# Two-layer transformer encoder over 512 tokens with split-precision matrix products

A Trainium2 kernel in Tile, and a series of changes to it. Each change is traced through the code, then its result is given.

The kernel keeps the residual stream transposed in `hT` and runs two layers: the first joins grouped-query and latent attention, the second uses windowed attention with a position bias, and each is followed by a squared-ReLU block. The operands of the large matmuls are split into a float32r high part and a remainder; `chunk` streams weights through `wp` on SP and splits them on ACT and DVE, and each call of `mm3` accumulates three products into a bank on TensorE. Large tiles live in thirty 4 KiB slots of the pool `big`, which the Python list `free` hands out first in, first out. `weave` interleaves the steps of an attention generator with those of a projection generator, and this fixes the order of the code. Semaphores and slot waits follow from that code order: a tile gets its slot at its first write and keeps it until its last access.

## The inputs

The reference program's inputs, by name, type and shape:

~~~text
x: float32 [1, 512, 1024]
norm_mix: float32 [2, 1024]
ev_w_in: float32 [1, 1024, 1440]
ev_a_q_norm: float32 [1, 64]
ev_a_k_norm: float32 [1, 64]
ev_b_q_norm: float32 [1, 384]
ev_b_w_uq: float32 [1, 384, 768]
ev_b_kv_norm: float32 [1, 256]
ev_b_w_ukv: float32 [1, 256, 1024]
ev_w_out: float32 [1, 1024, 1024]
od_w_qkv: float32 [1, 1024, 3072]
od_rpb: float32 [1, 16, 15, 31]
od_w_out: float32 [1, 1024, 1024]
norm_ffn: float32 [2, 1024]
ffn_w_up: float32 [2, 1024, 4096]
ffn_w_down: float32 [2, 4096, 1024]
final_norm: float32 [1024]
~~~

## The kernel

This version passes the check below.

~~~python
import math
from contextlib import ExitStack
import concourse.bass as bass
import concourse.tile as tile
from concourse import mybir
from concourse._compat import with_exitstack
F32 = mybir.dt.float32
F32R = mybir.dt.float32r
I32 = mybir.dt.int32
AF = mybir.ActivationFunctionType
ALU = mybir.AluOpType
AX = mybir.AxisListType
PSUM = bass.MemoryType.PSUM
S = 512
D = 1024
P = 128
KD = D // P
FF = 4 * D
EPS = 1e-6
NEG = -1e30
NSLOT = 30
ROWS = 8
COLS = 64
C_ID, C_I1, C_I2, C_ROPE = 0, 128, 178, 182
N_CST = C_ROPE + 4 * S
def f32(ap):
    return ap.bitcast(F32)
@with_exitstack
def encoder_kernel(ctx: ExitStack, tc: tile.TileContext, ins, out, dbg=None):
    nc = tc.nc
    PE, ACT, DVE, POOL, SP = nc.tensor, nc.scalar, nc.vector, nc.gpsimd, nc.sync
    big = ctx.enter_context(tc.tile_pool(name="big", bufs=1))
    wp = ctx.enter_context(tc.tile_pool(name="wp", bufs=3))
    scp = ctx.enter_context(tc.tile_pool(name="scp", bufs=5))
    pp = ctx.enter_context(tc.tile_pool(name="pp", bufs=4))
    tp = ctx.enter_context(tc.tile_pool(name="tp", bufs=6))
    ps = ctx.enter_context(tc.tile_pool(name="ps", bufs=1, space=PSUM))
    dr = ctx.enter_context(tc.tile_pool(name="dr", bufs=1, space=bass.MemoryType.DRAM))
    free = list(range(NSLOT))
    def take(n=1):
        assert len(free) >= n, "out of slots"
        got = [free.pop(0) for _ in range(n)]
        return got
    def give(*slots):
        free.extend(slots)
    cnt = [0]
    def nm(s):
        cnt[0] += 1
        return f"{s}_{cnt[0]}"
    class Slot:
        def __init__(self, dt=F32R):
            self.i = take()[0]
            self.t = big.tile([P, 1024], dt, tag=f"a{self.i}", name=nm("a"))
        def pair(self):
            return self.t.rearrange("p (a b) -> p a b", a=2)
        def free(self):
            give(self.i)
    def bank(tag, bufs):
        return ps.tile([P, 512], F32, tag=tag, bufs=bufs, name=nm(tag))
    def mmb():
        return bank("mm", 4)
    def sbk():
        return bank("s", 1)
    def stb():
        return bank("t", 2)
    def ob():
        return bank("o", 1)
    def scratch(dt=F32):
        return scp.tile([P, 512], dt, tag="sc", name=nm("sc"))
    def tiny(n, dt=F32):
        return tp.tile([P, n], dt, tag=f"ti{n}", name=nm("ti"))
    def keep(shape, dt, name):
        return big.tile(shape, dt, tag=name, name=name)
    cst = keep([P, C_ROPE], F32, "cst")
    ident = cst[:, C_ID : C_ID + P]
    hT = keep([P, KD, S], F32, "hT")
    gT = keep([P, 48], F32, "gT")
    ones = keep([P, P], F32, "ones")
    SP.dma_start(cst, ins["cst"][:, 0:C_ROPE])
    gs = Slot(F32)
    ACT.dma_start(gs.t[0:16, 0:P], ins["norm_mix"].rearrange("l (k p) -> (l k) p", p=P))
    xq = [Slot(F32) for _ in range(4)]
    xv = ins["x"].rearrange("b (j p) d -> (b p) j d", p=P)
    for q in range(4):
        (SP, ACT)[q % 2].dma_start(xq[q].t.rearrange("p (j d) -> p j d", j=4), xv[:, :, 256 * q : 256 * q + 256])
    POOL.memset(ones, 1.0)
    zeros = keep([P, 1], F32, "zeros")
    POOL.memset(zeros, 0.0)
    ACT.dma_start(gs.t[32:48, 0:P], ins["norm_ffn"].rearrange("l (k p) -> (l k) p", p=P))
    ACT.dma_start(gs.t[48:56, 0:P], ins["final_norm"].rearrange("(k p) -> k p", p=P))
    ACT.dma_start(gs.t[56:59, 0:P], ins["ev_b_q_norm"].rearrange("l (k p) -> (l k) p", p=P))
    ACT.dma_start(gs.t[59:61, 0:P], ins["ev_b_kv_norm"].rearrange("l (k p) -> (l k) p", p=P))
    for half in range(2):
        ACT.dma_start(gs.t[61:62, 64 * half : 64 * half + 64], ins["ev_a_q_norm"])
        ACT.dma_start(gs.t[62:63, 64 * half : 64 * half + 64], ins["ev_a_k_norm"])
    gp = stb()
    PE.transpose(gp[:, 0:16], gs.t[0:16, 0:P], ident[0:16, 0:16])
    DVE.tensor_copy(gT[:, 0:16], gp[:, 0:16])
    def gmix(l, k):
        return gT[:, 8 * l + k : 8 * l + k + 1]
    def gffn(l, k):
        return gT[:, 16 + 8 * l + k : 17 + 8 * l + k]
    def gfin(k):
        return gT[:, 32 + k : 33 + k]
    def rsqrt(v, n):
        y = tiny(n)
        yi = y.bitcast(I32)
        DVE.tensor_scalar(yi, v.bitcast(I32), 1, None, op0=ALU.logical_shift_right)
        DVE.tensor_scalar(yi, yi, -1, 0x5F3759DF, op0=ALU.mult, op1=ALU.add)
        hv = tiny(n)
        DVE.tensor_scalar(hv, v, -0.5, 1.0, op0=ALU.mult, op1=ALU.mult)
        for _ in range(3):
            a = tiny(n)
            DVE.tensor_tensor(a, y, y, op=ALU.mult)
            DVE.tensor_tensor(a, a, hv, op=ALU.mult)
            y2 = tiny(n)
            DVE.scalar_tensor_tensor(y2, a, 1.5, y, op0=ALU.add, op1=ALU.mult)
            y = y2
        return y
    def chunk(parts, nk, ncol, heads=None):
        raw = wp.tile([P, 1024], F32, tag="raw", name=nm("raw"))
        r3 = raw[:, 0 : nk * ncol].rearrange("p (k n) -> p k n", k=nk)
        for lo, n, src in parts:
            SP.dma_start(r3[:, :, lo : lo + n], src)
        hi = wp.tile([P, 1024], F32R, tag="whi", name=nm("whi"))
        lo_ = wp.tile([P, 1024], F32R, tag="wlo", name=nm("wlo"))
        m = nk * ncol
        v = lambda t: t[:, 0:m].rearrange("p (k n) -> p k n", k=nk)
        if heads is None:
            ACT.activation(hi[:, 0:m], raw[:, 0:m], AF.Copy)
            DVE.tensor_tensor(lo_[:, 0:m], raw[:, 0:m], f32(hi[:, 0:m]), op=ALU.subtract)
        else:
            na, nb = heads
            hn = ncol // (na + nb)
            r4 = r3.rearrange("p k (h e) -> p k h e", h=hn)
            for e0, n, o in ((0, na, 0), (na, nb, hn * na)):
                z = [v(t)[:, :, o : o + hn * n].rearrange("p k (h e) -> p k h e", h=hn) for t in (hi, lo_)]
                src = r4[:, :, :, e0 : e0 + n]
                ACT.activation(z[0], src, AF.Copy)
                DVE.tensor_tensor(z[1], src, f32(z[0]), op=ALU.subtract)
        return v(hi), v(lo_)
    def rows(w, k0, nk):
        return w[k0 * P : (k0 + nk) * P, :].rearrange("(k p) n -> p k n", p=P)
    def run(gen):
        for _ in gen:
            pass
    def chain(*gens):
        for g in gens:
            yield from g
    def weave(main, steps, fill, start=0.0, done=1.0):
        n, got, fl = 0, 0, list_len(fill)
        for _ in main:
            n += 1
            want = fl[1] * min(1.0, max(0.0, (n / steps - start) / (done - start)))
            while got < want and next(fl[0], None) is not None:
                got += 1
        for _ in fl[0]:
            pass
    def list_len(fill):
        return (iter(fill[0]), fill[1])
    flip = [0]
    def group(alt):
        flip[0] ^= 1
        if alt and flip[0]:
            return [sbk(), stb(), stb(), ob()]
        return [mmb() for _ in range(4)]
    def dense(w, xk, col0, ncols, evac, kstep=2, k0=0, alt=False):
        mt = [(o, min(P, ncols - o)) for o in range(0, ncols, P)]
        banks = group(alt) if len(mt) == 4 else [mmb() for _ in mt]
        nk = len(xk)
        for kk in range(0, nk, kstep):
            n = min(kstep, nk - kk)
            hi, lo = chunk([(0, ncols, rows(w, k0 + kk, n)[:, :, col0 : col0 + ncols])], n, ncols)
            for k in range(n):
                x = xk[kk + k]
                for b, (o, m) in zip(banks, mt):
                    mm3(b[0:m, :], hi[:, k, o : o + m], lo[:, k, o : o + m], x[:, 0, :], x[:, 1, :],
                        kk + k == 0, kk + k == nk - 1)
            if kk + n < nk:
                yield 1
        for j, (b, (o, m)) in enumerate(zip(banks, mt)):
            evac(j, b[0:m, :])
        yield 1
    def mm3(o, wh, wl, xh, xl, first, last):
        PE.matmul(o, wh, xh, start=first, stop=False)
        PE.matmul(o, wh, xl, start=False, stop=False)
        PE.matmul(o, wl, xh, start=False, stop=last)
    def split_g(src, g, dst):
        ACT.activation(dst[:, 0, :], src, AF.Copy, scale=g)
        DVE.scalar_tensor_tensor(dst[:, 1, :], src, g, f32(dst[:, 0, :]), op0=ALU.mult, op1=ALU.subtract)
    def natural(ap):
        return ap.rearrange("p (c r) -> p r c", r=ROWS)
    def sumsq_acc(k, acc, nat=False):
        sq = acc if k == 0 else scratch()
        if nat:
            ACT.activation(sq.rearrange("p (r c) -> p r c", r=ROWS), natural(hT[:, k, :]), AF.Square)
        else:
            ACT.activation(sq, hT[:, k, :], AF.Square)
        if k:
            POOL.tensor_tensor(acc, acc, sq, op=ALU.add)
    def compact_r(acc):
        b = stb()
        for i in range(4):
            PE.matmul(b[:, i : i + 1], acc[:, i * P : (i + 1) * P], ones[:, 0:1], start=True, stop=True)
        v = tiny(4)
        DVE.tensor_scalar(v, b[:, 0:4], 1.0 / D, EPS, op0=ALU.mult, op1=ALU.add)
        return rsqrt(v, 4)
    def bcast_cols(col_ap, nparts, bk):
        for i in range(4):
            PE.transpose(bk[0:nparts, i * P : (i + 1) * P], col_ap(i), ident)
    X = [Slot() for _ in range(KD)]
    acc = keep([P, S], F32, "acc")
    for k in range(KD):
        b = mmb()
        for j in range(4):
            o = 256 * j + P * (k % 2)
            PE.transpose(b[:, j * P : (j + 1) * P], xq[k // 2].t[:, o : o + P], ident)
        bt = b.rearrange("p (r c) -> p c r", r=ROWS)
        x3 = X[k].t.rearrange("p (a c r) -> p a c r", a=2, r=ROWS)
        g = gmix(0, k)
        ACT.activation(x3[:, 0], bt, AF.Copy, scale=g)
        DVE.scalar_tensor_tensor(x3[:, 1], bt, g, f32(x3[:, 0]), op0=ALU.mult, op1=ALU.subtract)
        DVE.tensor_copy(hT[:, k, :].rearrange("p (c r) -> p c r", r=ROWS), bt)
        sumsq_acc(k, acc)
    for s_ in xq:
        s_.free()
    gp = stb()
    PE.transpose(gp[:, 0:31], gs.t[32:63, 0:P], ident[32:63, 32:63])
    DVE.tensor_copy(gT[:, 16:47], gp[:, 0:31])
    gs.free()
    rpA, rpB = Slot(F32), Slot(F32)
    for j, s_ in enumerate((rpA, rpB)):
        SP.dma_start(s_.t, ins["cst"][:, C_ROPE + 2 * S * j : C_ROPE + 2 * S * (j + 1)])
    (cosA, sinA), (cosB, sinB) = ((s_.t[:, 0:S], s_.t[:, S:]) for s_ in (rpA, rpB))
    XP = [s_.pair() for s_ in X]
    w_in = ins["ev_w_in"][0]
    sw16 = [q ^ 16 for q in range(32)]
    sw8 = [q ^ 8 for q in range(32)]
    def rope(src, cos, sin, mask, n=P):
        sh = scratch()
        DVE.stream_shuffle(sh[0:n, :], src[0:n, :], mask)
        c = scratch()
        POOL.tensor_tensor(c[0:n, :], src[0:n, :], cos[0:n, :], op=ALU.mult)
        DVE.tensor_tensor(sh[0:n, :], sh[0:n, :], sin[0:n, :], op=ALU.mult)
        DVE.tensor_tensor(c[0:n, :], c[0:n, :], sh[0:n, :], op=ALU.add)
        return c
    def stats_to_tok(bk, n, name):
        st = scratch()
        ACT.activation(st[0:n, :], bk[0:n, :], AF.Copy)
        tb = stb()
        for i in range(4):
            PE.transpose(tb[:, i * n : (i + 1) * n], st[0:n, i * P : (i + 1) * P], ident[0:n, 0:n])
        v = keep([P, 4 * n], F32, name)
        v3 = v.rearrange("p (i n) -> p i n", i=4)
        DVE.tensor_tensor(v3, tb[:, 0 : 4 * n].rearrange("p (i n) -> p i n", i=4),
                          r0sq.unsqueeze(2).to_broadcast([P, 4, n]), op=ALU.mult)
        DVE.tensor_scalar(v, v, 1.0, EPS, op0=ALU.mult, op1=ALU.add)
        y = rsqrt(v, 4 * n)
        DVE.tensor_tensor(v3, y.rearrange("p (i n) -> p i n", i=4),
                          r0.unsqueeze(2).to_broadcast([P, 4, n]), op=ALU.mult)
        return v3
    QA = [Slot() for _ in range(4)]
    st1 = ob()
    def stat(src, idx, total, lhs, bk, n):
        sq = scratch()
        ACT.activation(sq, src, AF.Square)
        PE.matmul(bk[0:n, :], lhs, sq, start=idx == 0, stop=idx == total - 1)
    def ind1(t):
        return cst[:, C_I1 + 10 * t : C_I1 + 10 * t + 10]
    def ind2(t):
        return cst[:, C_I2 + 2 * t : C_I2 + 2 * t + 2]
    def ev_q(t, b):
        stat(b, t, 5, ind1(t), st1, 10)
        qg = scratch()
        ACT.activation(qg, b, AF.Copy, scale=gT[:, 45:46])
        rt = rope(qg, cosA, sinA, sw16)
        q = QA[t].pair()
        for e in range(2):
            a, z = 64 * e, 64 * (1 - e)
            ACT.activation(q[a : a + 64, e, :], rt[a : a + 64, :], AF.Copy)
            DVE.tensor_tensor(q[z : z + 64, e, :], rt[a : a + 64, :], f32(q[a : a + 64, e, :]), op=ALU.subtract)
    run(dense(w_in, XP, 0, 512, ev_q))
    r0 = keep([P, 4], F32, "r0")
    r0sq = keep([P, 4], F32, "r0sq")
    DVE.tensor_copy(r0, compact_r(acc))
    DVE.tensor_tensor(r0sq, r0, r0, op=ALU.mult)
    KA = [Slot() for _ in range(2)]
    VA = Slot()
    VAv = VA.t.rearrange("p (i v e) -> p i v e", i=4, v=2)
    cqS = [Slot() for _ in range(3)]
    ckS = [Slot() for _ in range(2)]
    hold = {}
    def ev_ka(b):
        stat(b, 4, 5, ind1(4), st1, 10)
        kg = scratch()
        ACT.activation(kg, b, AF.Copy, scale=gT[:, 46:47])
        krot = rope(kg, cosA, sinA, sw16)
        rs = stats_to_tok(st1, 10, "rsA")
        sc = keep([P, 4, 8], F32, "scA")
        DVE.tensor_scalar(sc, rs[:, :, 0:8], -0.125, 1.0, op0=ALU.mult, op1=ALU.mult)
        hold["scA"] = sc
        bk = stb()
        rx = scratch()
        DVE.tensor_copy(rx.rearrange("p (i v e) -> p i v e", i=4, v=2),
                        rs[:, :, 8:10].unsqueeze(3).to_broadcast([P, 4, 2, 64]))
        bcast_cols(lambda i: rx[:, i * P : (i + 1) * P], P, bk)
        kn = scratch()
        DVE.tensor_tensor(kn, krot, bk, op=ALU.mult)
        for v in range(2):
            a, z = 64 * v, 64 * (1 - v)
            kt = KA[v].pair()
            ACT.activation(kt[a : a + 64, 0, :], kn[a : a + 64, :], AF.Copy)
            DVE.tensor_tensor(kt[a : a + 64, 1, :], kn[a : a + 64, :], f32(kt[a : a + 64, 0, :]), op=ALU.subtract)
            SP.dma_start(f32(kt[z : z + 64, :, :]), f32(kt[a : a + 64, :, :]))
    def ev_va(b):
        vs = scratch()
        ACT.activation(vs, b, AF.Copy)
        tb = stb()
        for i in range(4):
            PE.transpose(tb[:, i * P : (i + 1) * P], vs[:, i * P : (i + 1) * P], ident)
        for i in range(4):
            src = tb[:, i * P : (i + 1) * P].rearrange("p (v e) -> p v e", v=2)
            ACT.activation(VAv[:, i, :, 0:64], src, AF.Copy, scale=r0[:, i : i + 1])
            DVE.scalar_tensor_tensor(VAv[:, i, :, 64:128], src, r0[:, i : i + 1], f32(VAv[:, i, :, 0:64]),
                                     op0=ALU.mult, op1=ALU.subtract)
    def ev_cq(t, b):
        stat2(t, b)
        split_g(b, gT[:, 40 + t : 41 + t], cqS[t].pair())
    def ev_ckv(t, b):
        stat2(3 + t, b)
        split_g(b, gT[:, 43 + t : 44 + t], ckS[t].pair())
    sqs = {}
    def stat2(t, b):
        sq = Slot(F32) if t in (0, 3) else sqs["s"]
        if t in (0, 3):
            sqs["s"] = sq
            ACT.activation(sq.t[:, 0:512], b, AF.Square)
        else:
            ACT.activation(sq.t[:, 512:1024], b, AF.Square)
            POOL.tensor_tensor(sq.t[:, 0:512], sq.t[:, 0:512], sq.t[:, 512:1024], op=ALU.add)
        if t in (2, 4):
            if t == 2:
                sqs["bk"] = stb()
            PE.matmul(sqs["bk"][0:2, :], ind2(0 if t == 2 else 1), sq.t[:, 0:512], start=t == 2, stop=t == 4)
            sq.free()
    def ev_g1(j, b):
        if j == 0:
            ev_ka(b)
        elif j == 1:
            ev_va(b)
        else:
            ev_cq(j - 2, b)
    run(dense(w_in, XP, 512, 512, ev_g1))
    rpA.free()
    PTS = {}
    def attn_head(passes, scale, vlhs, pair_tile, odd):
        o = ob()
        for half in range(2):
            pth, ptl = Slot(), Slot()
            h3 = pth.t.rearrange("p (k q) -> p k q", k=4)
            l3 = ptl.t.rearrange("p (k q) -> p k q", k=4)
            for u in range(2):
                i = 2 * half + u
                s = sbk()
                pl = passes(i)
                for n, (lh, rh) in enumerate(pl):
                    PE.matmul(s, lh, rh, start=n == 0, stop=n == len(pl) - 1)
                t = tiny(4)
                p = pp.tile([P, 512], F32, tag="p", name=nm("p"))
                DVE.tensor_tensor_reduce(p, s, zeros.to_broadcast([P, S]), op0=ALU.add, op1=ALU.min, scale=scale(i),
                                         scalar=3e38, accum_out=t[:, 1:2])
                ACT.activation(p, p, AF.Exp, bias=t[:, 1:2], scale=-1.0, accum_out=t[:, 2:3])
                DVE.reciprocal(t[:, 3:4], t[:, 2:3])
                POOL.tensor_scalar(p, p, t[:, 3:4], 1.0, op0=ALU.mult, op1=ALU.mult)
                tb = stb()
                for k in range(4):
                    PE.transpose(tb[:, k * P : (k + 1) * P], p[:, k * P : (k + 1) * P], ident)
                t3 = tb.rearrange("p (k q) -> p k q", k=4)
                ACT.activation(h3[:, :, u * P : (u + 1) * P], t3, AF.Copy)
                DVE.tensor_tensor(l3[:, :, u * P : (u + 1) * P], t3, f32(h3[:, :, u * P : (u + 1) * P]),
                                  op=ALU.subtract)
                if u == 0:
                    yield 1
            for k in range(4):
                for n, m3 in enumerate((h3, l3)):
                    PE.matmul(o[:, 256 * half : 256 * half + 256], vlhs(k), m3[:, k, :],
                              start=k == 0 and n == 0, stop=k == 3 and n == 1, skip_group_check=True)
            pth.free()
            ptl.free()
            if half == 0:
                yield 1
        fold_o(o, pair_tile, odd)
        yield 1
    def fold_o(o, pair_tile, odd):
        c = scratch()
        ACT.activation(c[0:64, :], o[64:128, :], AF.Copy)
        a = 64 * odd
        DVE.tensor_tensor(pair_tile[a : a + 64, :], o[0:64, :], c[0:64, :], op=ALU.add)
    def split(src, dst):
        ACT.activation(dst[:, 0, :], src, AF.Copy)
        DVE.tensor_tensor(dst[:, 1, :], src, f32(dst[:, 0, :]), op=ALU.subtract)
    O = []
    scA = hold["scA"]
    def attnA():
        for t in range(4):
            pt = scp.tile([P, S], F32, tag="pt", bufs=1, name=nm("pt"))
            for e in range(2):
                h = 2 * t + e
                kv = h // 4
                q, k = QA[t].pair(), KA[kv].pair()
                yield from attn_head(
                    lambda i, q=q, k=k, e=e: [(q[:, e, i * P : (i + 1) * P], k[:, z, :]) for z in range(2)],
                    lambda i, h=h: scA[:, i, h : h + 1], lambda kt, kv=kv: VAv[:, kt, kv, :], pt, e)
            QA[t].free()
            if t == 1:
                KA[0].free()
            if t == 3:
                KA[1].free()
                VA.free()
            os_ = Slot()
            split(pt, os_.pair())
            O.append(os_)
    kst = Slot()
    def ev_g2(j, b):
        if j == 0:
            ev_cq(2, b)
        elif j < 3:
            ev_ckv(j - 1, b)
        else:
            kc = scratch()
            ACT.activation(kc[0:32, :], b[0:32, :], AF.Copy)
            kr = rope(kc, cosB, sinB, sw8, 32)
            bk = stb()
            bcast_cols(lambda i: r0[:, i : i + 1].to_broadcast([P, 32]), 32, bk)
            DVE.tensor_tensor(kr[0:32, :], kr[0:32, :], bk[0:32, :], op=ALU.mult)
            kp = kst.pair()
            ACT.activation(kp[0:32, 0, :], kr[0:32, :], AF.Copy)
            DVE.tensor_tensor(kp[0:32, 1, :], kr[0:32, :], f32(kp[0:32, 0, :]), op=ALU.subtract)
    def prepB():
        yield from dense(w_in, XP, 1024, 416, ev_g2)
        for s_ in X:
            s_.free()
        sB = stats_to_tok(sqs["bk"], 2, "rsB")
        scB = keep([P, 4], F32, "scB")
        DVE.tensor_scalar(scB, sB[:, :, 0], -(96.0 ** -0.5), 1.0, op0=ALU.mult, op1=ALU.mult)
        bk = stb()
        bcast_cols(lambda i: sB[:, i, 1:2].to_broadcast([P, P]), P, bk)
        skvb = Slot(F32)
        ACT.activation(skvb.t[:, 0:512], bk, AF.Copy)
        hold["sB"], hold["scB"], hold["skvb"] = sB, scB, skvb
        yield 1
    w_uq, w_ukv = ins["ev_b_w_uq"][0], ins["ev_b_w_ukv"][0]
    CQ, CK = [s_.pair() for s_ in cqS], [s_.pair() for s_ in ckS]
    def projB(g, res):
        sB, skvb = hold["sB"], hold["skvb"]
        Q = [Slot() for _ in range(4)]
        ch = [chunk([(0, 384, rows(w_uq, 0, 2)[:, :, 384 * g : 384 * g + 384])], 2, 384, (64, 32)),
              chunk([(0, 384, rows(w_uq, 2, 1)[:, :, 384 * g : 384 * g + 384])], 1, 384, (64, 32))]
        banks = [mmb() for _ in range(3)]
        for k in range(3):
            hi, lo = (z[:, k % 2, :] for z in ch[k // 2])
            for m, b in enumerate(banks):
                sl = slice(m * P, (m + 1) * P)
                mm3(b, hi[:, sl], lo[:, sl], CQ[k][:, 0, :], CQ[k][:, 1, :], k == 0, k == 2)
        yield 1
        b = banks[2]
        qc = scratch()
        ACT.activation(qc, b, AF.Copy)
        qr = rope(qc, cosB, sinB, sw8)
        stg = Slot()
        split(qr, stg.pair())
        for j in range(4):
            SP.dma_start(f32(Q[j].pair()[64:96, :, :]), f32(stg.pair()[32 * j : 32 * j + 32, :, :]))
        stg.free()
        if g == 1:
            for s_ in cqS + [rpB]:
                s_.free()
        K = [Slot() for _ in range(4)]
        for j in range(4):
            SP.dma_start(f32(K[j].pair()[64:96, :, :]), f32(kst.pair()[0:32, :, :]))
        for j in range(4):
            b, a = banks[j // 2], 64 * (j % 2)
            q = Q[j].pair()
            ACT.activation(q[0:64, 0, :], b[a : a + 64, :], AF.Copy)
            DVE.tensor_tensor(q[0:64, 1, :], b[a : a + 64, :], f32(q[0:64, 0, :]), op=ALU.subtract)
        yield 1
        hi, lo = chunk([(0, 512, rows(w_ukv, 0, 2)[:, :, 512 * g : 512 * g + 512])], 2, 512, (64, 64))
        banks = [mmb() for _ in range(2)]
        for k in range(2):
            for m, b in enumerate(banks):
                sl = slice(m * P, (m + 1) * P)
                mm3(b, hi[:, k, sl], lo[:, k, sl], CK[k][:, 0, :], CK[k][:, 1, :], k == 0, k == 1)
        yield 1
        for m in range(2):
            kn = scratch()
            DVE.tensor_tensor(kn, banks[m], skvb.t[:, 0:512], op=ALU.mult)
            for e in range(2):
                kp = K[2 * m + e].pair()
                ACT.activation(kp[0:64, 0, :], kn[64 * e : 64 * e + 64, :], AF.Copy)
                if e == 0:
                    DVE.tensor_tensor(kp[0:64, 1, :], kn[0:64, :], f32(kp[0:64, 0, :]), op=ALU.subtract)
                else:
                    hi_t = scratch(F32R)
                    ACT.activation(hi_t[64:128, :], kn[64:128, :], AF.Copy)
                    DVE.tensor_tensor(kp[0:64, 1, :], kn[64:128, :], f32(hi_t[64:128, :]), op=ALU.subtract)
        yield 1
        V = [Slot() for _ in range(2)]
        for ip in range(2):
            b = mmb()
            v = V[ip].t.rearrange("p (i h e) -> p i h e", i=2, h=4)
            for ii in range(2):
                i = 2 * ip + ii
                for k in range(2):
                    ts = slice(i * P, (i + 1) * P)
                    o = b[:, 256 * ii : 256 * ii + 256]
                    wh, wl = hi[:, k, 256:512], lo[:, k, 256:512]
                    PE.matmul(o, CK[k][:, 0, ts], wh, start=k == 0, stop=False, skip_group_check=True)
                    PE.matmul(o, CK[k][:, 0, ts], wl, start=False, stop=False, skip_group_check=True)
                    PE.matmul(o, CK[k][:, 1, ts], wh, start=False, stop=k == 1, skip_group_check=True)
                src = b[:, 256 * ii : 256 * ii + 256].rearrange("p (h e) -> p h e", h=4)
                ACT.activation(v[:, ii, :, 0:64], src, AF.Copy, scale=sB[:, i, 1:2])
                DVE.scalar_tensor_tensor(v[:, ii, :, 64:128], src, sB[:, i, 1:2], f32(v[:, ii, :, 0:64]),
                                         op0=ALU.mult, op1=ALU.subtract)
        if g == 1:
            for s_ in ckS + [kst, skvb]:
                s_.free()
        res.extend((Q, K, V))
        yield 1
    def attnB(QKV):
        Q, K, V = QKV
        vv = [s_.t.rearrange("p (i h e) -> p i h e", i=2, h=4) for s_ in V]
        for t in range(2):
            pt = scp.tile([P, S], F32, tag="pt", bufs=1, name=nm("pt"))
            for e in range(2):
                j = 2 * t + e
                q, k = Q[j].pair(), K[j].pair()
                def passes(i, q=q, k=k):
                    ts = slice(i * P, (i + 1) * P)
                    return [(q[0:96, 0, ts], k[0:96, 0, :]), (q[0:96, 1, ts], k[0:96, 0, :]),
                            (q[0:96, 0, ts], k[0:96, 1, :])]
                yield from attn_head(passes, lambda i: hold["scB"][:, i : i + 1],
                          lambda kt, j=j: vv[kt // 2][:, kt % 2, j, :], pt, e)
                Q[j].free()
                K[j].free()
            os_ = Slot()
            split(pt, os_.pair())
            O.append(os_)
        for s_ in V:
            s_.free()
    def out_proj(w, c, k0, n):
        def ev(j, b):
            m = 4 * c + j
            DVE.tensor_tensor(hT[:, m, :], hT[:, m, :], b, op=ALU.add)
        yield from dense(w, [O[k].pair() for k in range(k0, k0 + n)], 512 * c, 512, ev, k0=k0)
    w_out = ins["ev_w_out"][0]
    B0, B1 = [], []
    weave(attnA(), 32, (chain(prepB(), projB(0, B0)), 10))
    weave(attnB(B0), 16, (chain(out_proj(w_out, 0, 0, 4), projB(1, B1)), 7))
    weave(attnB(B1), 16, (out_proj(w_out, 1, 0, 6), 3))
    run(out_proj(w_out, 0, 4, 4))
    run(out_proj(w_out, 1, 6, 2))
    for s_ in O:
        s_.free()
    O.clear()
    def mlp(l, after=None):
        X = [Slot() for _ in range(KD)]
        acc = keep([P, S], F32, "acc")
        for k in range(KD):
            split_g(hT[:, k, :], gffn(l, k), X[k].pair())
            sumsq_acc(k, acc)
        xp = [s_.pair() for s_ in X]
        r2b = keep([P, S], F32, "rb")
        for stage in range(2):
            U = [Slot() for _ in range(16)]
            for c in range(4):
                def ev(j, b, c=c):
                    u = U[4 * c + j].pair()
                    t = scratch()
                    ACT.activation(t, b, AF.Relu)
                    uu = scratch()
                    POOL.tensor_tensor(uu, t, t, op=ALU.mult)
                    ACT.activation(u[:, 0, :], uu, AF.Copy)
                    DVE.tensor_tensor(u[:, 1, :], uu, f32(u[:, 0, :]), op=ALU.subtract)
                run(dense(ins["ffn_w_up"][l], xp, 2048 * stage + 512 * c, 512, ev, alt=True))
            if stage == 0:
                b = stb()
                PE.matmul(b, ones, acc, start=True, stop=True)
                v = scratch()
                DVE.tensor_scalar(v, b, 1.0 / D, EPS, op0=ALU.mult, op1=ALU.add)
                DVE.reciprocal(r2b, v)
            else:
                for s_ in X:
                    s_.free()
            up = [s_.pair() for s_ in U]
            for c in range(2):
                def ev(j, b, c=c):
                    m = 4 * c + j
                    t = scratch()
                    DVE.tensor_tensor(t, b, r2b, op=ALU.mult)
                    DVE.tensor_tensor(hT[:, m, :], hT[:, m, :], t, op=ALU.add)
                    if stage == 1 and after:
                        after(m)
                run(dense(ins["ffn_w_down"][l], up, 512 * c, 512, ev, k0=16 * stage, alt=True))
            for s_ in U:
                s_.free()
    mlp(0)
    bx = dr.tile([16, 2, P, 256], F32, name="bx")
    R = Slot(F32)
    Fi = Slot(F32)
    Fe = Slot(F32)
    rpb = ins["od_rpb"][0]
    for qr in range(8):
        SP.dma_start(R.t[16 * qr : 16 * qr + 16, 0:248],
                       rpb.rearrange("h a b -> h (a b)")[:, (7 - qr) * 31 : (7 - qr) * 31 + 248])
    POOL.memset(Fi.t[:, 0:376], NEG)
    POOL.memset(Fe.t[:, 256:512], NEG)
    rv = R.t[:, 0:248].rearrange("p (k d) -> p d k", d=31)
    POOL.tensor_copy(Fi.t[:, 0:376].rearrange("p (j k) -> p j k", k=8)[:, 15:31, :], rv[:, 7:23, :])
    POOL.tensor_copy(Fe.t[:, 0:248].rearrange("p (j k) -> p j k", k=8), rv)
    bxv = bx.rearrange("h t (c r) k -> t c r h k", r=8)
    for c in range(16):
        SP.dma_start(bxv[0, c].rearrange("r h k -> r h k"), Fi.t[:, (15 - c) * 8 : (15 - c) * 8 + 256])
        v, off = (1, (7 - c) * 8) if c < 8 else (0, (23 - c) * 8)
        SP.dma_start(bxv[1, c][:, :, 128 * v : 128 * v + 128], Fe.t[:, off : off + 128])
        SP.dma_start(bxv[1, c][:, :, 128 - 128 * v : 256 - 128 * v], Fe.t[:, 256:384])
    R.free()
    Fi.free()
    Fe.free()
    X = [Slot() for _ in range(KD)]
    acc = keep([P, S], F32, "acc")
    for k in range(KD):
        split_g(hT[:, k, :], gmix(1, k), X[k].pair())
        sumsq_acc(k, acc)
    XP = [s_.pair() for s_ in X]
    w_qkv = ins["od_w_qkv"][0]
    def rows_r1():
        r1 = keep([P, 4], F32, "r1")
        DVE.tensor_copy(r1, compact_r(acc))
        bk = stb()
        bcast_cols(lambda i: r1[:, i : i + 1].to_broadcast([P, P]), P, bk)
        rb = keep([P, S], F32, "rb")
        ACT.activation(rb, bk, AF.Copy)
        hold["r1"], hold["rb"] = r1, rb
    def projC(g, res):
        Q = [Slot() for _ in range(2)]
        QE = [scp.tile([P, 2, P], F32R, tag="qe", bufs=4, name=nm("qe")) for _ in range(2)]
        K = [Slot() for _ in range(4)]
        V = [Slot() for _ in range(2)]
        banks = [mmb() for _ in range(4)]
        for kk in range(0, KD, 2):
            src = rows(w_qkv, kk, 2)
            hi, lo = chunk([(0, 256, src[:, :, 256 * g : 256 * g + 256]),
                            (256, 256, src[:, :, D + 256 * g : D + 256 * g + 256])], 2, 512)
            for k in range(2):
                x = XP[kk + k]
                for m, b in enumerate(banks):
                    mm3(b, hi[:, k, m * P : (m + 1) * P], lo[:, k, m * P : (m + 1) * P], x[:, 0, :], x[:, 1, :],
                        kk + k == 0, kk + k == KD - 1)
            yield 1
        if g == 0:
            rows_r1()
        r1, rb = hold["r1"], hold["rb"]
        for t in range(2):
            qn = scratch()
            DVE.scalar_tensor_tensor(qn, banks[t], 0.125, rb, op0=ALU.mult, op1=ALU.mult)
            kn = scratch()
            DVE.tensor_tensor(kn, banks[2 + t], rb, op=ALU.mult)
            q = Q[t].pair()
            for e in range(2):
                a, z = 64 * e, 64 * (1 - e)
                ACT.activation(q[a : a + 64, e, :], qn[a : a + 64, :], AF.Copy)
                DVE.tensor_tensor(q[z : z + 64, e, :], qn[a : a + 64, :], f32(q[a : a + 64, e, :]), op=ALU.subtract)
                kt = K[2 * t + e].pair()
                ACT.activation(kt[a : a + 64, 0, :], kn[a : a + 64, :], AF.Copy)
                DVE.tensor_tensor(kt[a : a + 64, 1, :], kn[a : a + 64, :], f32(kt[a : a + 64, 0, :]), op=ALU.subtract)
                SP.dma_start(f32(kt[z : z + 64, :, :]), f32(kt[a : a + 64, :, :]))
                for z in range(2):
                    SP.dma_start(f32(QE[t][:, e, 64 * z : 64 * z + 64]), f32(q[:, e, 448 - 448 * z : 512 - 448 * z]))
        yield 1
        banks = [mmb() for _ in range(2)]
        for kk in range(0, KD, 4):
            hi, lo = chunk([(0, 256, rows(w_qkv, kk, 4)[:, :, 2 * D + 256 * g : 2 * D + 256 * g + 256])], 4, 256)
            for k in range(4):
                x = XP[kk + k]
                first, last = kk + k == 0, kk + k == KD - 1
                for i in range(4):
                    o = banks[i // 2][:, 256 * (i % 2) : 256 * (i % 2) + 256]
                    ts = slice(i * P, (i + 1) * P)
                    PE.matmul(o, x[:, 0, ts], hi[:, k, :], start=first and i % 2 == 0, stop=False, skip_group_check=True)
                    PE.matmul(o, x[:, 0, ts], lo[:, k, :], start=False, stop=False, skip_group_check=True)
                    PE.matmul(o, x[:, 1, ts], hi[:, k, :], start=False, stop=last, skip_group_check=True)
            if kk == 0:
                yield 1
        for i in range(4):
            v = V[i // 2].t.rearrange("p (i h e) -> p i h e", i=2, h=4)[:, i % 2]
            src = banks[i // 2][:, 256 * (i % 2) : 256 * (i % 2) + 256].rearrange("p (h e) -> p h e", h=4)
            ACT.activation(v[:, :, 0:64], src, AF.Copy, scale=r1[:, i : i + 1])
            DVE.scalar_tensor_tensor(v[:, :, 64:128], src, r1[:, i : i + 1], f32(v[:, :, 0:64]),
                                     op0=ALU.mult, op1=ALU.subtract)
        res.extend((Q, QE, K, V))
        yield 1
    def attnC(g, QKV):
        Q, QE, K, V = QKV
        vv = [s_.t.rearrange("p (i h e) -> p i h e", i=2, h=4) for s_ in V]
        for t in range(2):
            pt = scp.tile([P, S], F32, tag="pt", bufs=1, name=nm("pt"))
            for e in range(2):
                j = 2 * t + e
                hd = 4 * g + j
                bias = scp.tile([P, 2, 256], F32, tag="bias", bufs=2, name=nm("bias"))
                SP.dma_start(bias, bx[hd].rearrange("t q k -> q t k"))
                q, k = Q[t].pair(), K[j].pair()
                pth, ptl = Slot(), Slot()
                sb, pe, T1, T2 = None, None, None, None
                for n_, u in enumerate((3, 0, 1, 2)):
                    if n_ % 2 == 0:
                        sb = sbk()
                    s = sb[:, 256 * (n_ % 2) : 256 * (n_ % 2) + 256]
                    if u < 3:
                        lh = q[:, e, 64 + 128 * u : 192 + 128 * u]
                        rh = [k[:, z, 128 * u : 128 * u + 256] for z in range(2)]
                    else:
                        lh = QE[t][:, e, :]
                        rh = [k[:, z, :].rearrange("p (a b) -> p a b", b=128)[:, 0:4:3, :] for z in range(2)]
                    for n in range(2):
                        PE.matmul(s, lh, rh[n], start=n == 0, stop=n == 1, skip_group_check=True)
                    tt = tiny(4)
                    pt2 = pp.tile([P, 512], F32, tag="p", name=nm("p"))
                    sp, p = pt2[:, 0:256], pt2[:, 256:512]
                    DVE.tensor_tensor_reduce(sp, s, bias[:, 0 if u < 3 else 1, :], op0=ALU.add, op1=ALU.min,
                                             scale=-1.0, scalar=3e38, accum_out=tt[:, 0:1])
                    ACT.activation(p, sp, AF.Exp, bias=tt[:, 0:1], scale=-1.0, accum_out=tt[:, 1:2])
                    DVE.reciprocal(tt[:, 2:3], tt[:, 1:2])
                    POOL.tensor_scalar(p, p, tt[:, 2:3], 1.0, op0=ALU.mult, op1=ALU.mult)
                    yield 1
                    if u == 3:
                        pe = p
                        T1 = stb()
                        PE.transpose(T1[:, 0:128], p[:, 0:128], ident)
                    elif u == 0:
                        PE.transpose(T1[:, 128:256], p[:, 0:128], ident)
                        PE.transpose(T1[:, 256:384], p[:, 128:256], ident)
                    elif u == 1:
                        PE.transpose(T1[:, 384:512], p[:, 0:128], ident)
                        ACT.activation(pth.t[:, 448:896], T1[:, 64:512], AF.Copy)
                        DVE.tensor_tensor(ptl.t[:, 448:896], T1[:, 64:512], f32(pth.t[:, 448:896]), op=ALU.subtract)
                        T2 = stb()
                        PE.transpose(T2[:, 384:512], pe[:, 128:256], ident)
                        PE.transpose(T2[:, 0:128], p[:, 128:256], ident)
                    else:
                        PE.transpose(T2[:, 128:256], p[:, 0:128], ident)
                        PE.transpose(T2[:, 256:384], p[:, 128:256], ident)
                        ACT.activation(pth.t[:, 0:448], T2[:, 0:448], AF.Copy)
                        DVE.tensor_tensor(ptl.t[:, 0:448], T2[:, 0:448], f32(pth.t[:, 0:448]), op=ALU.subtract)
                o = ob()
                spans = [(1, 640, 256, 64), (0, 448, 192, 0), (2, 0, 256, 192), (3, 256, 192, 320)]
                first = True
                for kt, lo, n, q0 in spans:
                    for m in (pth, ptl):
                        PE.matmul(o[:, q0 : q0 + n], vv[kt // 2][:, kt % 2, j, :], m.t[:, lo : lo + n],
                                  start=first, stop=kt == 3 and m is ptl, skip_group_check=True)
                        first = False
                pth.free()
                ptl.free()
                fold_o(o, pt, e)
                K[j].free()
            Q[t].free()
            os_ = Slot()
            split(pt, os_.pair())
            O.append(os_)
        for s_ in V:
            s_.free()
    w_out1 = ins["od_w_out"][0]
    sets = [[] for _ in range(4)]
    run(projC(0, sets[0]))
    for g in range(3):
        weave(attnC(g, sets[g]), 16, (projC(g + 1, sets[g + 1]), 7))
    for s_ in X:
        s_.free()
    weave(attnC(3, sets[3]), 16, (out_proj(w_out1, 0, 0, 6), 3))
    run(out_proj(w_out1, 1, 0, 6))
    run(out_proj(w_out1, 0, 6, 2))
    run(out_proj(w_out1, 1, 6, 2))
    for s_ in O:
        s_.free()
    O.clear()
    def after(m):
        if m == 0:
            hold["acc"] = keep([P, S], F32, "acc")
        sumsq_acc(m, hold["acc"], True)
    mlp(1, after)
    Y = [Slot(F32) for _ in range(4)]
    G = [Slot(F32) for _ in range(4)]
    for k in range(KD):
        g = G[k // 2].t[:, S * (k % 2) : S * (k % 2) + S]
        POOL.tensor_scalar(g.rearrange("p (r c) -> p r c", r=ROWS), natural(hT[:, k, :]), gfin(k), 1.0,
                           op0=ALU.mult, op1=ALU.mult)
    rf = compact_r(hold["acc"])
    ov = out.rearrange("b (j p) d -> (b j) p d", p=P)
    for q in range(2):
        for j in range(4):
            b = (mmb, stb)[j % 2]()
            for kk in range(4):
                k = 4 * q + kk
                o = S * (k % 2) + j * P
                PE.transpose(b[:, kk * P : (kk + 1) * P], G[k // 2].t[:, o : o + P], ident)
            dst = Y[j].t[:, S * q : S * q + S]
            if j % 2:
                ACT.activation(dst, b, AF.Copy, scale=rf[:, j : j + 1])
            else:
                DVE.tensor_scalar(dst, b, rf[:, j : j + 1], 1.0, op0=ALU.mult, op1=ALU.mult)
            (SP, ACT)[j % 2].dma_start(ov[j][:, S * q : S * q + S], dst)
def constants():
    import numpy as np
    def tables(d):
        half = d // 2
        inv = np.float32(10000.0) ** (-np.arange(0, half, 2, dtype=np.float32) / np.float32(half))
        tok = np.arange(S)
        pos = [(tok % ROWS).astype(np.float32), (tok // ROWS).astype(np.float32)]
        cos, sin = np.zeros((P, S), np.float32), np.zeros((P, S), np.float32)
        n = half // 2
        for p in range(P):
            e = p % d
            ang = pos[e // half] * inv[e % n]
            cos[p] = np.cos(ang)
            sin[p] = np.sin(ang) * (-1.0 if (e % half) < n else 1.0)
        return cos, sin
    c = np.zeros((P, N_CST), np.float32)
    c[:, C_ID : C_ID + P] = np.eye(P)
    for t in range(5):
        c[0:64, C_I1 + 10 * t + 2 * t] = 1.0 / 64
        c[64:128, C_I1 + 10 * t + 2 * t + 1] = 1.0 / 64
    c[:, C_I2] = 1.0 / 384
    c[:, C_I2 + 3] = 1.0 / 256
    for j, a in enumerate(tables(64) + tables(32)):
        c[:, C_ROPE + j * S : C_ROPE + (j + 1) * S] = a
    return c
_INS = ["x", "norm_mix", "ev_w_in", "ev_a_q_norm", "ev_a_k_norm", "ev_b_q_norm", "ev_b_w_uq", "ev_b_kv_norm",
        "ev_b_w_ukv", "ev_w_out", "od_w_qkv", "od_rpb", "od_w_out", "norm_ffn", "ffn_w_up", "ffn_w_down",
        "final_norm"]
def kernel(**inputs):
    import numpy as np
    import concourse.bacc as _bacc
    from concourse.bass_utils import run_bass_kernel_spmd as _run
    nc = _bacc.Bacc("TRN2", target_bir_lowering=False, num_devices=1)
    arrays, aps = {}, {}
    for name in _INS + ["cst"]:
        a = np.ascontiguousarray(inputs[name] if name != "cst" else constants())
        arrays[f"in_{name}_dram"] = a
        aps[name] = nc.dram_tensor(f"in_{name}_dram", a.shape, mybir.dt.from_np(a.dtype), kind="ExternalInput").ap()
    out = nc.dram_tensor("out_0_dram", (1, S, D), F32, kind="ExternalOutput").ap()
    with tile.TileContext(nc) as tc:
        encoder_kernel(tc, aps, out)
    r = _run(nc, [arrays], core_ids=[0])
    return r.results[0]["out_0_dram"]
~~~

## The check

Each version is built for the chip and then run in the instruction-level simulator with its race detector on. The run must end, and the outputs must be finite and agree with the reference within bounds. A version can fail by a data race (a PSUM bank conflict among them), a semaphore race, a deadlock, NaN or inf, wrong values, a read of memory that it has not written, or a refusal by the build. The simulator fills memory that was never written with NaN and refuses most reads of bytes that still belong to an earlier tile. Tile gives a tile its slot at its first write; tiles of one tag take their slots in the order in which the code first writes them, while other ready work may be reordered; a deadlock over slots is found when the kernel is built.

## Change 1, to the kernel above

~~~diff
--- before.py
+++ after.py
@@ -31,7 +31,7 @@
     PE, ACT, DVE, POOL, SP = nc.tensor, nc.scalar, nc.vector, nc.gpsimd, nc.sync
     big = ctx.enter_context(tc.tile_pool(name="big", bufs=1))
     wp = ctx.enter_context(tc.tile_pool(name="wp", bufs=3))
-    scp = ctx.enter_context(tc.tile_pool(name="scp", bufs=5))
+    scp = ctx.enter_context(tc.tile_pool(name="scp", bufs=6))
     pp = ctx.enter_context(tc.tile_pool(name="pp", bufs=4))
     tp = ctx.enter_context(tc.tile_pool(name="tp", bufs=6))
     ps = ctx.enter_context(tc.tile_pool(name="ps", bufs=1, space=PSUM))
~~~

The change raises the default `bufs` of the pool `scp` from 5 to 6, so that the tag `sc` has one more slot. Two things are to be checked: whether all SBUF pools together still fit in a partition's usable bytes with the larger `scp`, and whether the tags `pt`, `qe` and `bias` keep the slot counts given in their own `tile` calls.

`big` holds 30 slots of 4,096 bytes and 22,300 bytes of `keep` tiles: 145,180 per partition. `wp` has three tags of three 4,096-byte tiles: 36,864. In `scp`, six `sc` slots of 2,048 bytes make 12,288, and `pt`, `qe` and `bias` add 2,048, 4,096 and 4,096: 22,528. `pp` asks for four tiles of 2,048 bytes, 8,192, and `tp` for six each of 16, 160 and 32 bytes, 1,248.

The Trainium skill's page "SBUF — State Buffer" gives 224 KiB less 16 KiB of descriptor scratch, which is 212,992 bytes. After `big`, `wp` and `scp`, at most 8,420 remain, while `pp` and `tp` need 9,440. Rounding tiles up only adds to the demand. With five `sc` slots the sum is 211,964, so the spare bytes, at most 1,028, are fewer than the 2,048 of one more slot.

`pt`, `qe` and `bias` pass `bufs=1`, `bufs=4` and `bufs=2` themselves, so they do not grow and this place holds. The pools opened after `scp`, `pp` first, lack room, and the kernel cannot be built.

Verdict: the build refuses it.

Result: the version was refused by the build.

~~~text
ValueError: Not enough space for pool "pp" with 8 kb per partition, max_allocated=0 in MemoryType.SB. There was 7.96875 kb per partition left
  Pool allocated at kernel.py:35
  line 853, in kernel: encoder_kernel(tc, aps, out)
~~~

## Change 2, to the kernel above

~~~diff
--- before.py
+++ after.py
@@ -454,6 +454,8 @@
     def projB(g, res):
         sB, skvb = hold["sB"], hold["skvb"]
         Q = [Slot() for _ in range(4)]
+        K = [Slot() for _ in range(4)]
+        V = [Slot() for _ in range(2)]
         ch = [chunk([(0, 384, rows(w_uq, 0, 2)[:, :, 384 * g : 384 * g + 384])], 2, 384, (64, 32)),
               chunk([(0, 384, rows(w_uq, 2, 1)[:, :, 384 * g : 384 * g + 384])], 1, 384, (64, 32))]
         banks = [mmb() for _ in range(3)]
@@ -471,13 +473,8 @@
         split(qr, stg.pair())
         for j in range(4):
             SP.dma_start(f32(Q[j].pair()[64:96, :, :]), f32(stg.pair()[32 * j : 32 * j + 32, :, :]))
+            SP.dma_start(f32(K[j].pair()[64:96, :, :]), f32(kst.pair()[0:32, :, :]))
         stg.free()
-        if g == 1:
-            for s_ in cqS + [rpB]:
-                s_.free()
-        K = [Slot() for _ in range(4)]
-        for j in range(4):
-            SP.dma_start(f32(K[j].pair()[64:96, :, :]), f32(kst.pair()[0:32, :, :]))
         for j in range(4):
             b, a = banks[j // 2], 64 * (j % 2)
             q = Q[j].pair()
@@ -504,7 +501,6 @@
                     ACT.activation(hi_t[64:128, :], kn[64:128, :], AF.Copy)
                     DVE.tensor_tensor(kp[0:64, 1, :], kn[64:128, :], f32(hi_t[64:128, :]), op=ALU.subtract)
         yield 1
-        V = [Slot() for _ in range(2)]
         for ip in range(2):
             b = mmb()
             v = V[ip].t.rearrange("p (i h e) -> p i h e", i=2, h=4)
@@ -521,9 +517,6 @@
                 ACT.activation(v[:, ii, :, 0:64], src, AF.Copy, scale=sB[:, i, 1:2])
                 DVE.scalar_tensor_tensor(v[:, ii, :, 64:128], src, sB[:, i, 1:2], f32(v[:, ii, :, 0:64]),
                                          op0=ALU.mult, op1=ALU.subtract)
-        if g == 1:
-            for s_ in ckS + [kst, skvb]:
-                s_.free()
         res.extend((Q, K, V))
         yield 1
     def attnB(QKV):
@@ -554,8 +547,12 @@
         yield from dense(w, [O[k].pair() for k in range(k0, k0 + n)], 512 * c, 512, ev, k0=k0)
     w_out = ins["ev_w_out"][0]
     B0, B1 = [], []
+    def freeB():
+        for s_ in cqS + ckS + [kst, hold["skvb"], rpB]:
+            s_.free()
+        return iter(())
     weave(attnA(), 32, (chain(prepB(), projB(0, B0)), 10))
-    weave(attnB(B0), 16, (chain(out_proj(w_out, 0, 0, 4), projB(1, B1)), 7))
+    weave(attnB(B0), 16, (chain(projB(1, B1), freeB(), out_proj(w_out, 0, 0, 4)), 7))
     weave(attnB(B1), 16, (out_proj(w_out, 1, 0, 6), 3))
     run(out_proj(w_out, 0, 4, 4))
     run(out_proj(w_out, 1, 6, 2))
~~~

The change takes `K` and `V` at the top of `projB`, moves its frees into `freeB`, called among `chain`'s arguments, and puts `projB(1, B1)` before `out_proj`. Two things are to be checked: whether `free` holds enough slots at every `take` in both `projB` calls, and whether no slot that `freeB` returns is rewritten before `projB(1, B1)` last reads its old tile.

When `projB(0)` starts, sixteen slots are held: two `O`, two `QA`, `KA[1]`, `VA`, `freeB`'s eight, and one `pth`, `ptl` pair. Fourteen are free and ten are taken. In `projB(1)`, four `O`, the first ten and a pair are held, so again fourteen are free. The four left cover `stg`, so every `take` succeeds.

`freeB()` runs while the arguments are built. The eight slots already free go to the first pair, `Q`, `K[0]` and `K[1]`; `K[2]`, `K[3]` and `V[0]` get `cqS`'s, and `V[1]` gets `ckS[0]`'s. `cqS` is read only in the first step, before those tiles are written.

At `ip` = 1, ACT's first write of `V[1]` waits until `ckS[0]` is released. The `ii` = 1 matmuls still read `CK[0]` and write the same bank `b` that this ACT reads. The Trainium skill's page "PSUM — Partial Sum Buffer" calls such overlap a collision, so they are ordered after it. ACT waits for the slot, the slot for the matmuls, the matmuls for ACT. `pth`, on `ckS[1]`'s slot, stops `attnB(B0)` behind the same matmuls.

Verdict: it deadlocks.

Result: the version deadlocked.

~~~text
DeadlockException: Deadlock detected!
Tile a_417_1840 (needed by I-1841, InstActivation from kernel.py::400) is waiting for a slot of tag 'a2' of pool 'big' (bufs=1); all of that tag's slots are held by a_234_1122.
Tile a_408_1813 (needed by I-1830, InstActivation from kernel.py::379) is waiting for a slot of tag 'a26' of pool 'big' (bufs=1); all of that tag's slots are held by a_87_433.
Tile t_429_1900 (needed by I-1901, InstMatmult from kernel.py::377) is waiting for a slot of tag 't' of pool 'ps' (bufs=2); all of that tag's slots are held by t_413_1825, t_421_1869.
Tile a_394_1741 (needed by I-2090, InstActivation from kernel.py::517) is waiting for a slot of tag 'a25' of pool 'big' (bufs=1); all of that tag's slots are held by a_86_432.
[cut]
~~~

## Change 3, to the kernel above

~~~diff
--- before.py
+++ after.py
@@ -656,7 +656,6 @@
                 for m, b in enumerate(banks):
                     mm3(b, hi[:, k, m * P : (m + 1) * P], lo[:, k, m * P : (m + 1) * P], x[:, 0, :], x[:, 1, :],
                         kk + k == 0, kk + k == KD - 1)
-            yield 1
         if g == 0:
             rows_r1()
         r1, rb = hold["r1"], hold["rb"]
@@ -676,7 +675,6 @@
                 SP.dma_start(f32(kt[z : z + 64, :, :]), f32(kt[a : a + 64, :, :]))
                 for z in range(2):
                     SP.dma_start(f32(QE[t][:, e, 64 * z : 64 * z + 64]), f32(q[:, e, 448 - 448 * z : 512 - 448 * z]))
-        yield 1
         banks = [mmb() for _ in range(2)]
         for kk in range(0, KD, 4):
             hi, lo = chunk([(0, 256, rows(w_qkv, kk, 4)[:, :, 2 * D + 256 * g : 2 * D + 256 * g + 256])], 4, 256)
@@ -689,8 +687,6 @@
                     PE.matmul(o, x[:, 0, ts], hi[:, k, :], start=first and i % 2 == 0, stop=False, skip_group_check=True)
                     PE.matmul(o, x[:, 0, ts], lo[:, k, :], start=False, stop=False, skip_group_check=True)
                     PE.matmul(o, x[:, 1, ts], hi[:, k, :], start=False, stop=last, skip_group_check=True)
-            if kk == 0:
-                yield 1
         for i in range(4):
             v = V[i // 2].t.rearrange("p (i h e) -> p i h e", i=2, h=4)[:, i % 2]
             src = banks[i // 2][:, 256 * (i % 2) : 256 * (i % 2) + 256].rearrange("p (h e) -> p h e", h=4)
~~~

The change removes every `yield 1` of `projC` but the last, so that `weave` runs each call in one piece between two steps of `attnC`. Two things are to be checked: whether `sets[g + 1]` is filled before `attnC(g + 1, ...)` unpacks it with the step count still 7, and whether the `mm`, `sc` and `qe` tiles of `projC` get slots without waiting on later `attnC` code.

`res.extend((Q, QE, K, V))` stands before the remaining `yield 1`. In `weave`, `n` = 1 gives `want` = 7/16, so one `next` runs all of `projC(g + 1)` up to that yield. At `n` = 3, `want` is 21/16 and `next` returns `None`, which ends the inner loop. The list is therefore full after the first of `attnC`'s sixteen steps, and `attnC(g + 1, ...)` unpacks it only in the following `weave`; a count of 7 costs nothing.

At that step eight `X`, eight `Q`, `K`, `V`, one `pth`, `ptl` pair and at most four `O` are held, and `projC` takes the last eight of thirty. `attnC` uses only `s`, `t` and `o` banks. `projC`'s four `mm` banks are read into `qn` and `kn` before its two `V` banks are written. `qn` and `kn` occupy two `sc` slots per pass, and `attnC` carries no `sc` tile over a yield, since `c` is used up inside `fold_o`. The four `qe` slots hold two groups, and group `g - 1` has been read by then. Every wait is on earlier code.

Verdict: it passes the check.

Result: the version passed the check.

## Change 4, to the kernel above

~~~diff
--- before.py
+++ after.py
@@ -530,7 +530,7 @@
         Q, K, V = QKV
         vv = [s_.t.rearrange("p (i h e) -> p i h e", i=2, h=4) for s_ in V]
         for t in range(2):
-            pt = scp.tile([P, S], F32, tag="pt", bufs=1, name=nm("pt"))
+            pt = scratch()
             for e in range(2):
                 j = 2 * t + e
                 q, k = Q[j].pair(), K[j].pair()
~~~

The change makes `pt` in `attnB` a `scratch()` tile, so that it shares the five `sc` slots instead of using the single `pt` slot. Two things are to be checked: whether the `sc` tiles written by `fold_o` and the woven `projB` and `out_proj` code can all get slots while `pt` holds one, and whether `pt` keeps both heads' halves until `split` reads them.

`pt` is first written by the DVE add in the even head's `fold_o`, next to `c`, and last read by `split` after the odd head. For `t` = 0 it spans steps 4 to 8 of `weave`, where the seven fill steps fall at `n` = 1, 3, 5, 7, 10, 12 and 14. The first two belong to `out_proj`, so `n` = 5 is `projB`'s matmul step without `sc` tiles, and `n` = 7 writes `qc` and `rope`'s `sh` and `c`: three beside `pt`. For `t` = 1, from step 12, `kn` and `hi_t` make two beside it, and the step at `n` = 14 writes none. The odd head's `fold_o` adds one `c`. In `attnB(B1)` only `out_proj` is woven in, which writes no `sc` tile. At most four of five slots have accesses still to come, so no `sc` write waits on later code.

`scratch()` gives `[P, 512]` in F32, equal to `[P, S]`. `pair_tile[a : a + 64, :]` covers partitions 0 to 63 for `e` = 0 and 64 to 127 for `e` = 1. The slot stays held until both reads in `split(pt, os_.pair())`, so both halves survive.

Verdict: it passes the check.

Result: the version passed the check.
